# A change to a kernel

A Trainium2 kernel in Tile. Each change is traced through the code before it is run; then its result is given, and at the end why.

## The inputs

From the reference program:

~~~python
D_MODEL = 1024
BATCH = 1
SEQ = 512
DEPTH = 1
MEM_LEN = 256
MIX_WIDTH = 768
N_BRANCHES = 3
RNN_BLOCKS = 8
RNN_BLOCK = MIX_WIDTH // RNN_BLOCKS
RNN_CONV = 4
LRU_C = 8.0
GLA_HEADS = 4
GLA_DK = MIX_WIDTH // 2 // GLA_HEADS
GLA_DV = MIX_WIDTH // GLA_HEADS
GLA_LOW_RANK = 16
GLA_NORMALIZER = 16.0
GLA_CHUNK = 64
MEM_HEADS = 4
MEM_HEAD_DIM = MIX_WIDTH // MEM_HEADS
D_FF = 3 * D_MODEL
FFN_CONV = 3
EPS = 1e-6
IN_SPLITS = (MIX_WIDTH, GLA_HEADS * GLA_DK, GLA_HEADS * GLA_DK, GLA_HEADS * GLA_DV,
             GLA_HEADS * GLA_DV, GLA_LOW_RANK, MEM_HEADS * MEM_HEAD_DIM, N_BRANCHES * D_MODEL)
N_IN = sum(IN_SPLITS)
kernel_name = "hybrid_rglru_gla_memxattn_convffn"
~~~

The reference program's inputs, by name, type and shape:

~~~text
x: float32 [1, 512, 1024]
mem: float32 [1, 256, 1024]
norm_mix: float32 [1, 1024]
w_in: float32 [1, 1024, 6928]
rnn_conv_w: float32 [1, 4, 768]
rnn_conv_b: float32 [1, 768]
rg_w_a: float32 [1, 8, 96, 96]
rg_b_a: float32 [1, 8, 96]
rg_w_x: float32 [1, 8, 96, 96]
rg_b_x: float32 [1, 8, 96]
rg_lambda: float32 [1, 768]
gla_w_decay: float32 [1, 16, 384]
gla_b_decay: float32 [1, 384]
gla_norm: float32 [1, 768]
mem_norm: float32 [1, 1024]
w_mem_kv: float32 [1, 1024, 1536]
w_branch: float32 [1, 3, 768, 1024]
w_out: float32 [1, 1024, 1024]
norm_ffn: float32 [1, 1024]
w_up: float32 [1, 1024, 6144]
ffn_conv_w: float32 [1, 3, 6144]
ffn_conv_b: float32 [1, 6144]
w_down: float32 [1, 3072, 1024]
final_norm: float32 [1024]
~~~

## The kernel

This version passes the check below. Parts that the changes do not touch are left out, as marked.

~~~python
from contextlib import ExitStack
import concourse.bass as bass
import concourse.tile as tile
from concourse import mybir
from concourse._compat import with_exitstack
from concourse.masks import make_identity
F32 = mybir.dt.float32
F32R = mybir.dt.float32r
BF16 = mybir.dt.bfloat16
I32 = mybir.dt.int32
U8 = mybir.dt.uint8
AF = mybir.ActivationFunctionType
ALU = mybir.AluOpType
AX = mybir.AxisListType
PSUM = bass.MemoryType.PSUM
P = 128
D = 1024
KD = D // P
S = 512
NT = S // P
MEM = 256
NMT = MEM // P
MIX = 768
NM = MIX // P
H = 4
DK = 96
DV = 192
CH = 64
LOW = 16
KZ = 5 * LOW
FF = 3072
NF = FF // P
EPS = 1e-6
LRU_C = 8.0
NSLOT = 51
NWB = 4
AHEAD = 2
BRANCHES = (2, 0, 1)
NRAW = 3
HT = S // 2
NWARM = 9
C_GMIX = 0
C_CONVW, C_CONVB, C_BA, C_BX, C_LAM = 8, 40, 48, 56, 64
C_BDEC, C_GNORM, C_FCW, C_FCB = 72, 76, 82, 226
C_GMEM = 274
NPAR = 282
NB = 8
HALF = D // 2
@with_exitstack
def trunk(ctx: ExitStack, tc: tile.TileContext, x, xT, mem, memT, par, wdecay, wch, wv, wg, wmk,
          wmv, wrg, wbr, wout, wup, wdown, wdown2, gffn, gfin, out):
    nc = tc.nc
    pool = lambda name, bufs, **kw: ctx.enter_context(tc.tile_pool(name=name, bufs=bufs, **kw))
    const = pool("const", 1)
    wpool = pool("wpool", NWB)
    hpool = pool("hpool", 1)
    apool = pool("apool", NSLOT)
# ... lines 58 to 61 left out
    def nm(s):
        uid[0] += 1
        return f"{s}_{uid[0]}"
    def fslot(shape=(P, S)):
        return apool.tile(list(shape), F32, tag="s", name=nm("f"))
    def rslot(shape=(P, S)):
        return apool.tile(list(shape), F32R, tag="s", name=nm("r"))
    def mslot(dt=F32, shape=(P, S)):
        return hpool.tile(list(shape), dt, tag="m", name=nm("m"), bufs=8)
    def bank(shape=(P, S)):
        return psm.tile(list(shape), F32, tag="mm", name=nm("mm"))
    def sbank(shape=(P, S)):
        return pss.tile(list(shape), F32, tag="sm", name=nm("sm"))
    def stat(n, p=P):
        return small.tile([p, n], F32, tag=f"st{n}", name=nm("st"), bufs=12)
    def split(hi, lo, src, eng=None):
        nc.scalar.activation(hi, src, AF.Copy)
        return (eng or nc.vector).tensor_tensor(out=lo, in0=src, in1=hi.bitcast(F32), op=ALU.subtract)
    def mm3(ps, terms, first=True, last=True, more=False):
        seq = [p for a, b, c, d in terms for p in ((a, c), (a, d))] + [(b, c) for a, b, c, d in terms]
        for i, (l, r) in enumerate(seq):
            nc.tensor.matmul(ps, lhsT=l, rhs=r, start=first and i == 0,
                             stop=last and i == len(seq) - 1, skip_group_check=more)
    def rsqrt(v):
        n = v.shape[-1]
        y, h, t = stat(n), stat(n), stat(n)
        yi = y.bitcast(I32)
        nc.vector.tensor_scalar(out=yi, in0=v.bitcast(I32), scalar1=1, scalar2=None, op0=ALU.logical_shift_right)
        nc.vector.tensor_scalar(out=yi, in0=yi, scalar1=-1, scalar2=0x5F3759DF, op0=ALU.mult, op1=ALU.add)
        nc.vector.tensor_scalar(out=h, in0=v, scalar1=-0.5, scalar2=None, op0=ALU.mult)
        for _ in range(3):
            nc.vector.tensor_tensor(out=t, in0=y, in1=y, op=ALU.mult)
            nc.vector.tensor_tensor(out=t, in0=t, in1=h, op=ALU.mult)
            nc.vector.scalar_tensor_tensor(out=y, in0=t, scalar=1.5, in1=y, op0=ALU.add, op1=ALU.mult)
        return y
    def meansq(src, acc, width):
        junk = small.tile([P, src.shape[-1]], BF16, tag="junk", name=nm("junk"), bufs=2)
        return nc.scalar.activation(junk, src, AF.Square, scale=width ** -0.5, accum_out=acc)
    prog = []
    loads = []
    behind = {}
    def unit(dram, n, fn, parts=1, after=()):
        w = {}
        i = sum(1 for k, *_ in prog if k == "unit")
        def ready():
            w["w"] = fetch(dram, n, parts, after)
            for h in behind.get(i, ()):
                h()
        prog.append(("unit", [(AHEAD, ready)], lambda: fn(w["w"])))
    def made_unit(pre, fn):
        prog.append(("unit", pre, fn))
    def step(fn):
        prog.append(("step", [], fn))
    def weave(units, steps, lead=0):
        done, m = 0, max(1, len(units) - lead)
        for i, u in enumerate(units):
            unit(*u)
            upto = len(steps) * max(0, i + 1 - lead) // m
            for s in steps[done:upto]:
                step(s)
            done = max(done, upto)
        for s in steps[done:]:
            step(s)
    def fetch(dram, n, parts, after=()):
        p = dram.shape[0]
        raw = wpool.tile([p, n], F32, tag="raw", name=nm("raw"), bufs=NRAW)
        loads.append(nc.sync.dma_start(raw, dram))
        if parts in (1, 3):
            hi = wpool.tile([p, n], F32R, tag="whi", name=nm("whi"))
            lo = wpool.tile([p, n], F32R, tag="wlo", name=nm("wlo"))
# ... lines 132 to 141 left out
        def w(j, m):
            q, r = divmod(j, m // 2)
            return tuple(a[:, r * n // m:(r + 1) * n // m] for a in ts[q])
# ... lines 145 to 148 left out
        for v, (_, pre, _) in enumerate(units):
# ... lines 150 to 158 left out
    HB = D // 2
    prm = const.tile([P, NPAR], F32, name="prm")
    nc.sync.dma_start(prm[:, :KD], par[:, :KD])
    ident = const.tile([P, P], F32, name="ident")
    make_identity(nc, ident)
    ones = const.tile([P, P], F32, name="ones")
    nc.gpsimd.memset(ones, 1.0)
    warm = const.tile([P, P], F32, name="warm")
    nc.vector.memset(warm, 0.0)
    nc.scalar.activation(stat(1), warm[:, 0:1], AF.Exp)
    ps = sbank((P, P))
    for _ in range(NWARM):
        nc.tensor.matmul(ps, lhsT=warm, rhs=warm, start=True, stop=True)
    def col(c, p=P):
        return prm[:p, c:c + 1]
    def add_square(acc, a):
        sq = fslot(a.shape)
        nc.scalar.activation(sq, a, AF.Square, scale=D ** -0.5)
        if acc is not None:
            nc.vector.tensor_tensor(out=sq, in0=sq, in1=acc, op=ALU.add)
        return sq
    def mean_square(acc, n):
        ps, v = sbank((P, n)), stat(n)
        for t in range(n):
            nc.tensor.matmul(ps[:, t:t + 1], lhsT=acc[:, t * P:(t + 1) * P], rhs=ones[:, 0:1], start=True, stop=True)
        nc.vector.tensor_scalar(out=v, in0=ps, scalar1=EPS, scalar2=None, op0=ALU.add)
        return v
    def row_bcast(rstd, n):
        rb = sbank((P, n * P))
        for t in range(n):
            dg = small.tile([P, P], F32, tag="dg", name=nm("dg"), bufs=2)
            nc.vector.tensor_scalar(out=dg, in0=ident, scalar1=rstd[:, t:t + 1], scalar2=None, op0=ALU.mult)
            nc.tensor.matmul(rb[:, t * P:(t + 1) * P], lhsT=ones, rhs=dg, start=True, stop=True)
        o = fslot((P, n * P))
        nc.scalar.activation(o, rb, AF.Copy)
        return o
    def channel_major(w, ks, rhs, lo=0, hi=S, ps=None):
        ps = bank() if ps is None else ps
        mm3(ps[:, lo:hi], [w(k, ks) + tuple(r[:, lo:hi] for r in rhs(k)) for k in range(ks)])
        return ps
    def token_units(dram, n, lhs, nt, evac, nk=4):
        pst = []
        def fn(i, w):
            if i == 0:
                pst.extend(bank((P, n)) for _ in range(nt))
            for t in range(nt):
                mm3(pst[t], [(*lhs(2 * i + j, t), *w(j, 2)) for j in range(2)], i == 0, i == nk - 1)
                if i == nk - 1:
                    evac(t, pst[t])
        return [(dram[i], 2 * n, lambda w, i=i: fn(i, w)) for i in range(nk)]
    def token_held(dram, n, lhs, nt, evac, between=None, nk=4):
        ws = []
        def fn(i, w):
            ws.append(w)
            if i < nk - 1:
                return
            for t in range(nt):
                ps = bank((P, n))
                for c in range(nk):
                    mm3(ps, [(*lhs(2 * c + j, t), *ws[c](j, 2)) for j in range(2)], c == 0, c == nk - 1)
                    if c == 0 and t >= 2 and between is not None:
                        between(t - 2)
                evac(t, ps)
        return [(dram[i], 2 * n, lambda w, i=i: fn(i, w), 2) for i in range(nk)]
    def seven(src, n, np, lhs, pre, read, far=AHEAD, chained=False, more=6,
              late=(10, 7)):
        raw, w, banks = {}, {}, {}
        def load(q, p):
            raw[q, p] = [fslot((P, n)) for _ in range(2)]
            for j in range(2):
                loads.append(nc.sync.dma_start(raw[q, p][j], src(q, p)[:, j, :]))
        def add(to, q, p):
            for j in range(2):
                nc.gpsimd.dma_start(raw[to, p][j], src(q, p)[:, j, :], accum_op=ALU.add)
        def direct(q, p):
            raw[q, p] = wpool.tile([P, 2, n], F32, tag="raw", name=nm("raw"), bufs=NRAW)
            loads.append(nc.sync.dma_start(raw[q, p], src(q, p)))
        def ready(key, q, p):
            hi = wpool.tile([P, 2, n], F32R, tag="whi", name=nm("whi"))
            lo = wpool.tile([P, 2, n], F32R, tag="wlo", name=nm("wlo"))
            if isinstance(raw[q, p], list):
                for j in range(2):
                    split(hi[:, j, :], lo[:, j, :], raw[q, p][j])
            else:
                split(hi, lo, raw.pop((q, p)))
            w[key, p] = hi, lo
        def run(key, p):
            ws = w.pop((key, p))
            b = "b" if chained and key == "a1" else key[0]
            new = key in (("a1", "a2", "c1") if chained else ("a1", "b1", "c1"))
            for i in range(2):
                if new and p == 0:
                    banks[b, i] = bank((P, n))
                mm3(banks[b, i], [(*lhs(key, p, j, i), ws[0][:, j, :], ws[1][:, j, :]) for j in range(2)],
                    new and p == 0, p == np - 1, not new)
                if p == np - 1:
                    read(key, i, banks[b, i])
        steps = {
            "a1": ("B11", [(6, lambda p: load("B11", p))]),
            "a2": ("B21", [(far, lambda p: direct("B21", p))]),
            "c1": ("B11", [(more, lambda p: add("B11", "B12", p))]),
            "c2": ("B22", [(far, lambda p: direct("B22", p))]),
            "b1": ("B11", [(more, lambda p: add("B11", "B22", p))]),
            "b2": ("B12", [(late[0], lambda p: load("B12", p)), (late[1], lambda p: add("B12", "B22", p))]),
            "b3": ("B11", [(more, lambda p: add("B11", "B21", p))]),
        }
        us = []
        for key, (q, before) in steps.items():
            for p in range(np):
                us.append(([(m, lambda f=f, p=p: f(p)) for m, f in before] +
                           [(AHEAD, lambda key=key, q=q, p=p: ready(key, q, p))] +
                           [(m, lambda f=f, p=p: f(p)) for m, f in pre.get(key, ())],
                           lambda key=key, p=p: run(key, p)))
        return us
    def run(*parts):
        for p in parts:
            if isinstance(p, tuple):
                unit(*p)
            else:
                for v in p:
                    made_unit(*v) if isinstance(v, tuple) else step(v)
    def blend(us, fast, steps=()):
        for i, u in enumerate(us):
            unit(*u)
            for l, f in ((fast, lambda v: made_unit(*v)), (steps, step)):
                for v in l[len(l) * i // len(us):len(l) * (i + 1) // len(us)]:
                    f(v)
    hh = hpool.tile([P, KD, S], F32R, name="hh", tag="hh")
    hl = hpool.tile([P, KD, S], F32R, name="hl", tag="hl")
    xs = {"T": [mslot() for _ in range(KD)], "r": []}
    def x_split(ks):
        for k in ks:
            r, g, src = (rslot(), rslot()), col(C_GMIX + k), xs["T"][k]
            nc.scalar.activation(r[0], src, AF.Copy, scale=g)
            nc.vector.scalar_tensor_tensor(out=r[1], in0=src, scalar=g, in1=r[0].bitcast(F32),
                                           op0=ALU.mult, op1=ALU.subtract)
            xs["r"].append(r)
    def x_squares(ks):
        for k in ks:
            xs["acc"] = add_square(xs.get("acc"), xs["T"][k])
    def x_rstd():
        xs["rstd"] = r = rsqrt(mean_square(xs.pop("acc"), NT))
        xs["sc"], xs["nsc"] = (const.tile([P, NT], F32, name=n) for n in ("xsc", "xnsc"))
        nc.vector.tensor_scalar(out=xs["sc"], in0=r, scalar1=DV ** -0.5, scalar2=None, op0=ALU.mult)
        nc.vector.tensor_scalar(out=xs["nsc"], in0=r, scalar1=-DV ** -0.5, scalar2=None, op0=ALU.mult)
    def x_bcast():
        xs["rb"] = row_bcast(xs["rstd"], NT)
    def x_norm(k):
        f = xs["h", k] = fslot()
        nc.vector.scalar_tensor_tensor(out=f, in0=xs["T"][k], scalar=col(C_GMIX + k), in1=xs["rb"],
                                       op0=ALU.mult, op1=ALU.mult)
        split(hh[:, k, :], hl[:, k, :], f)
    mq = []
    def queries(ps):
        r = (rslot(), rslot())
        if len(mq) % 3 == 1:
            for q, own, other in zip(r, (slice(0, 64), slice(64, P)), (slice(64, P), slice(0, 64))):
                nc.scalar.activation(q[own], ps[own], AF.Copy)
                nc.vector.tensor_tensor(out=q[other], in0=ps[own], in1=q[own].bitcast(F32), op=ALU.subtract)
        else:
            split(*r, ps)
        mq.append(r)
    def start():
        n = 3
        raw = [wpool.tile([P, D], F32, tag="raw", name=nm("raw"), bufs=NRAW) for _ in range(n)]
        whi, wlo = ([[wpool.tile([P, D], F32R, tag=t, name=nm(t))] for _ in range(2)] + [[rslot(), rslot()]]
                    for t in ("whi", "wlo"))
        def w(a, u, k, m=1):
            j, k = divmod(k, KD // len(a[u]))
            return a[u][j][:, k * P:(k + m) * P]
# ... lines 329 to 340 left out
        ps = [bank() for _ in range(n)]
# ... lines 342 to 351 left out
    xn = [lambda k=k: x_norm(k) for k in range(KD)]
# ... lines 353 to 358 left out
    def mem_load(i):
        raw = wpool.tile([P, 4, MEM], F32, tag="raw", name=nm("raw"), bufs=NRAW)
        nc.sync.dma_start(raw, memT[:, 4 * i:4 * i + 4, :])
        def use():
            for j in range(4):
                r, g = rslot((P, 2, MEM)), col(C_GMEM + 4 * i + j)
                nc.scalar.activation(r[:, 0, :], raw[:, j, :], AF.Copy, scale=g)
                nc.vector.scalar_tensor_tensor(out=r[:, 1, :], in0=raw[:, j, :], scalar=g,
                                               in1=r[:, 0, :].bitcast(F32), op0=ALU.mult, op1=ALU.subtract)
                mT.append(r)
            for j in (0, 2):
                mst["acc"] = add_square(mst.get("acc"), raw[:, j:j + 2, :])
        use()
    def mem_rstd():
        with tc.high_priority():
            mem_rsqrt(mst.pop("acc"))
    def mem_rsqrt(acc):
        nc.vector.tensor_tensor(out=acc[:, 0, :], in0=acc[:, 0, :], in1=acc[:, 1, :], op=ALU.add)
        mst["r"] = rsqrt(mean_square(acc[:, 0, :], NMT))
    def mem_bcast():
        mst["rb"] = row_bcast(mst["r"], NMT)
    mk = []
    pending = []
    def key_unit(i):
        def fn(w):
            ps = bank((P, MEM))
            mm3(ps, [(*w(k, KD), mT[k][:, 0, :], mT[k][:, 1, :]) for k in range(KD)])
            pending.append((i, ps))
            while i >= 3 and pending:
                keys(*pending.pop(0))
        return wmk[i], D, fn
    def keys(i, ps):
        f = fslot((P, MEM))
        nc.vector.tensor_tensor(out=f, in0=ps, in1=mst["rb"], op=ALU.mult)
        if i % 3 != 1:
            r = rslot((P, 2, MEM))
            split(r[:, 0, :], r[:, 1, :], f)
            mk.append(r)
            return
        for own, other in ((slice(0, 64), slice(64, P)), (slice(64, P), slice(0, 64))):
            r = rslot((P, 2, MEM))
            nc.gpsimd.memset(r[other, 1, :].bitcast(F32), 0.0)
            split(r[own, 0, :], r[own, 1, :], f[own])
            nc.scalar.activation(r[other, 0, :], f[own], AF.Copy)
            mk.append(r)
    mvp = []
    def mem_values():
        mvp.extend([[[mslot(F32R, (P, 2, 256)) for j in range(2)] for pr in range(2)] for t in range(NMT)])
        for t in range(NMT):
            for pr in range(2):
                for j in range(2):
                    nc.gpsimd.memset(mvp[t][pr][j][:, 0, DV:].bitcast(F32), 0.0)
    def value_units(pr):
        def evac(t, ps):
            hi, lo = (m[:, :, 0:DV] for m in mvp[t][pr])
            src, g = ps.rearrange("p (a b) -> p a b", a=2), mst["r"][:, t:t + 1]
            nc.scalar.activation(hi, src, AF.Copy, scale=g)
            nc.vector.scalar_tensor_tensor(out=lo, in0=src, scalar=g, in1=hi.bitcast(F32),
                                           op0=ALU.mult, op1=ALU.subtract)
        return token_units(wmv[pr], 2 * DV, lambda k, t: tuple(mT[k][:, j, t * P:(t + 1) * P] for j in range(2)),
                           NMT, evac)
    behind[1] = [lambda: mem_load(0)]
    vu = value_units(0) + value_units(1)
    step(mem_rstd)
    ku = [key_unit(i) for i in range(NM)]
    weave(ku[:3], xn[2:4])
    step(mem_bcast)
    weave(ku[3:], xn[4:6])
    weave(vu[:2], xn[6:] + [mem_values])
    weave(vu[2:], [])
    hT = lambda k, t: (hh[:, k, t * P:(t + 1) * P], hl[:, k, t * P:(t + 1) * P])
    def proj_in(i, evac):
        return wch[i], D, lambda w: evac(channel_major(w, KD, lambda k: (hh[:, k, :], hl[:, k, :])))
    xr = [None] * NB
    def conv(src, b):
        f = fslot((DK, S))
        nc.scalar.activation(f, src, AF.Identity, scale=col(C_CONVW + 24 + b, DK), bias=col(C_CONVB + b, DK))
        for j in (2, 1, 0):
            n = 3 - j
            nc.vector.scalar_tensor_tensor(out=f[:, n:], in0=src[:, :S - n], scalar=col(C_CONVW + 8 * j + b, DK),
                                           in1=f[:, n:], op0=ALU.mult, op1=ALU.add)
        xr[b] = f
    qs, ks, zr = [], [], []
    dpool = pool("spill", 1, space=bass.MemoryType.DRAM)
    qk = [dpool.tile([DK, S], F32, tag=f"qk{i}", name=nm("qk")) for i in range(2 * H)]
    def piece(ps, i):
        b, r = divmod(i, 3)
        if r == 0:
            zr.append(fslot((DK, S)))
        nc.scalar.activation(zr[b][32 * r:32 * r + 32, :], ps[DK:P], AF.Copy)
        if r == 2:
            conv(zr[b], 4 + b)
    def rnn_evac(ps, i):
        conv(ps[:DK], i)
        piece(ps, i)
    def qk_evac(ps, i):
        f = fslot()
        nc.scalar.activation(f[:DK], ps[:DK], AF.Copy, scale=DK ** -0.5 if i < 4 else 1.0)
        nc.gpsimd.dma_start(qk[i], f[:DK])
        piece(ps, 4 + i)
    oc = []
    def attention(pr):
        probs, PT = [], [[None] * NMT for _ in range(2)]
        def scores(t):
            ps = sbank((P, 2, MEM))
            tk = slice(t * P, (t + 1) * P)
            for j in range(2):
                m, n = 3 * pr + 2 * j, 4 * pr + 3 * j
                mm3(ps[:, j, :], [(mq[m][0][:, tk], mq[m][1][:, tk], mk[n][:, 0, :], mk[n][:, 1, :])], True, False)
                q, k = mq[3 * pr + 1][j], mk[4 * pr + 1 + j]
                for i in range(2):
# ... lines 470 to 483 left out
        def flip(j):
            for mt in range(NMT):
                pt = sbank()
                for t in range(NT):
                    nc.tensor.transpose(pt[:, t * P:(t + 1) * P], probs[t][:, j, mt * P:(mt + 1) * P], ident)
                PT[j][mt] = (rslot(), rslot())
                split(*PT[j][mt], pt)
        def values(i):
            ps = sbank()
            mm3(ps, [(*(m.rearrange("p a b -> p (a b)")[:, c:c + P] for m in mvp[mt][pr]), *PT[j][mt])
                     for c, j in (((0, 0),), ((128, 0), (192, 1)), ((320, 1),))[i] for mt in range(NMT)])
            r = (rslot(), rslot())
            split(*r, ps)
            oc.append(r)
# ... lines 498 to 509 left out
        def gate(ps):
            g[0] = fslot()
            nc.scalar.activation(g[0], ps, AF.Sigmoid)
        def proj(w):
            pp = channel_major(w, NM, lambda k: acts[k])
            if n == BRANCHES[0]:
                merged.append(mslot())
                nc.vector.tensor_tensor(out=merged[d], in0=pp, in1=g[0], op=ALU.mult)
                return
            nc.vector.tensor_tensor(out=g[0], in0=pp, in1=g[0], op=ALU.mult)
            nc.vector.tensor_tensor(out=merged[d], in0=merged[d], in1=g[0], op=ALU.add)
            if n == BRANCHES[2]:
                r = (rslot(), rslot())
                split(*r, merged[d])
                mr.append(r)
        return [proj_in(18 + 8 * n + d, gate), (wbr[n, d], MIX, proj)]
    lsc, nsc = const.tile([P, NB], F32, name="lsc"), const.tile([P, NB], F32, name="nsc")
    def lru_rate():
        with tc.issue_after(lru["split"].ins):
            lru_rates()
# ... lines 530 to 548 left out
    def lru_split(b):
        lru["x", b] = (rslot((DK, S)), rslot((DK, S)))
        lru["split"] = split(*lru["x", b], xr[b])
    def lru_weights(g):
        return wrg[g], 8 * DK, lambda w: lru.__setitem__(("w", g), w), 2
    def lru_gates(b):
        w = lru["w", b // 4]
        for kind in range(2):
            ps = bank((DK, S))
            mm3(ps, [(*w(4 * kind + b % 4, 8), *lru["x", b])])
            lru[kind, b] = f = fslot((DK, S))
            nc.scalar.activation(f, ps, AF.Sigmoid, bias=col((C_BA, C_BX)[kind] + b, DK))
        del lru["x", b]
    def lru_decay(g):
        bs = range(4 * g, 4 * g + 4)
        for b in bs:
            lru["aw", b] = fslot((DK, S)), fslot((DK, S))
            nc.scalar.activation(lru["aw", b][0], lru[0, b], AF.Exp, scale=lsc[:DK, b:b + 1])
        for b in bs:
            r = lru[0, b]
            lru["last"] = nc.scalar.activation(r, r, AF.Tanh, scale=nsc[:DK, b:b + 1])
    def lru_square(b):
        a, w = lru["aw", b]
        nc.vector.tensor_tensor(out=w, in0=a, in1=a, op=ALU.mult)
        nc.vector.scalar_tensor_tensor(out=w, in0=w, scalar=1.0, in1=lru.pop((0, b)), op0=ALU.add, op1=ALU.mult)
    def lru_root(g):
        with tc.issue_after(lru["last"].ins):
            for i in range(4):
                w = lru["aw", 4 * g + i][1]
                nc.scalar.activation(w, w, AF.Sqrt)
    of = []
# ... lines 580 to 596 left out
    def lru_out(t):
        oa.append((rslot(), rslot()))
        split(*oa[t], of[t])
    gla = {}
    def decay_load():
        wy = gla["raw"] = fslot((KZ, H, DK))
        nc.gpsimd.memset(wy, 0.0)
        for c in range(0, KZ, 2 * LOW):
            nc.gpsimd.dma_start(wy[c:c + LOW], wdecay)
    each = lambda fn, bs: [lambda b=b: fn(b) for b in bs]
    lo, hi = range(4), range(4, 8)
    b2 = [u for d in range(KD) for u in branch(2, oc, d)]
# ... lines 609 to 618 left out
    HP = 2 * DV
# ... lines 620 to 622 left out
    chm = const.tile([DK, S], F32, name="chm")
    nc.gpsimd.memset(chm, 1.0)
    nc.gpsimd.memset(chm.rearrange("p (n c) -> p n c", c=P)[:, :, 0:1], 0.0)
    mki = const.tile([P, NT, P], U8, name="mki")
    def causal():
        msk = fslot((P, NT, P))
        nc.gpsimd.memset(msk, 1.0)
        nc.gpsimd.affine_select(out=msk, in_=msk, compare_op=ALU.is_ge, fill=0.0, base=0, pattern=[[0, NT], [1, P]],
                                channel_multiplier=-1)
        nc.vector.tensor_copy(mki, msk)
    hsum = {}
    def h_add(a, b, op, p):
        o = fslot((P, 2, HT))
        def piece(v, j):
            if not isinstance(v, tuple):
                return v[:, j, :]
            r, c = v
            return xs["h", 4 * c - 4 + 2 * p + j][:, (r - 1) * HT:r * HT]
        for j in range(2):
            nc.vector.tensor_tensor(out=o[:, j, :], in0=piece(a, j), in1=piece(b, j), op=op)
        return o
    def h_ready(key, p):
        a, hsum[key, p] = hsum[key, p], (rslot((P, 2, HT)), rslot((P, 2, HT)))
        split(*hsum[key, p], a)
    def h_sum1(p):
        hsum["c1", p] = gla["s1", p] = h_add((2, 1), (2, 2), ALU.subtract, p)
    def h_sum4(p):
        hsum["b2", p] = h_add((1, 1), (2, 1), ALU.subtract, p)
        b1 = hsum["b1", p] = h_add(gla.pop(("s1", p)), (1, 1), ALU.subtract, p)
        hsum["c2", p] = h_add((1, 2), b1, ALU.add, p)
    def h_lhs(key, p, j, i):
        tk = slice(i * P, (i + 1) * P)
        if (key, p) in hsum:
            return tuple(a[:, j, tk] for a in hsum[key, p])
        k = 2 * p + j + (4 if key in ("a2", "b3") else 0)
        t = 2 + i if key == "b3" else i
        return hh[:, k, t * P:(t + 1) * P], hl[:, k, t * P:(t + 1) * P]
    def v_read(key, i, ps):
        tt = nc.vector.tensor_tensor
# ... lines 662 to 673 left out
        elif key in ("c1", "c2"):
# ... lines 675 to 677 left out
        elif key in ("b1", "b2"):
# ... lines 679 to 686 left out
    def silu(t, hp):
        z = gla.pop(("z", t, hp))
        s = fslot((P, 2, DV))
        nc.scalar.activation(flat2(s), z, AF.Sigmoid)
        nc.vector.tensor_tensor(out=flat2(s), in0=flat2(s), in1=z, op=ALU.mult)
        sg[t][hp] = s
    def g_read(key, i, z):
        tt = nc.vector.tensor_tensor
        if key in ("a1", "a2"):
            d = gla[("g", i) if key == "a1" else ("z", i, 0)] = fslot((P, HP))
            nc.scalar.activation(d, z, AF.Copy)
        elif key in ("c1", "c2"):
            d = gla["z", i + 2 if key == "c1" else i, 1] = fslot((P, HP))
            tt(out=d, in0=z, in1=gla["g", i], op=ALU.subtract)
        elif key in ("b1", "b2"):
# ... lines 702 to 706 left out
    def v_fast():
        pre = {k: [(2, lambda p, k=k: h_ready(k, p))] for k in ("c1", "c2", "b1", "b2")}
        pre["c1"].append((6, h_sum1))
        pre["c2"].append((6, h_sum4))
        return seven(lambda q, p: wv[p, int(q[1]) - 1, int(q[2]) - 1], HP + LOW, 2, h_lhs,
                     pre, v_read, 4)
    def g_fast():
        return seven(lambda q, p: wg[p, int(q[1]) - 1, int(q[2]) - 1], HP, 2, h_lhs, {}, g_read, 4)
    def decay_weights():
        wy = gla.pop("raw")
        r = gla["wy"] = rslot((KZ, H, DK))
        nc.scalar.activation(r, wy, AF.Copy)
        lo = slice(4 * LOW, KZ)
        nc.vector.tensor_tensor(out=r[lo], in0=wy[lo], in1=r[lo].bitcast(F32), op=ALU.subtract)
    def decay_in():
        pz = sbank((KZ, S))
        for t in range(NT):
            nc.tensor.transpose(pz[:, t * P:(t + 1) * P], gla["zd"][:, t, :], ident)
        z = gla["z"] = rslot((KZ, S))
        nc.scalar.activation(z, pz, AF.Copy)
        lo = slice(2 * LOW, 3 * LOW)
        nc.vector.tensor_tensor(out=z[lo], in0=pz[lo], in1=z[lo].bitcast(F32), op=ALU.subtract)
    ea, gc = [], []
    def qk_back():
        for i in range(2 * H):
            f = fslot()
            nc.gpsimd.dma_start(f[:DK], qk[i])
            (qs if i < 4 else ks).append(f)
    def decay_logit(h):
        ps = sbank((DK, S))
        nc.tensor.matmul(ps, lhsT=gla["wy"][:, h, :], rhs=gla["z"], start=True, stop=True)
        b = col(C_BDEC + h, DK)
        f, m = fslot((DK, S)), fslot((DK, S))
        nc.scalar.activation(f, ps, AF.Abs, bias=b)
        nc.vector.tensor_scalar(out=m, in0=ps, scalar1=b, scalar2=0.0, op0=ALU.add, op1=ALU.min)
        ea.append(f)
        gc.append(m)
    def decay_log():
        for h in range(H):
            last = nc.scalar.activation(ea[h], ea[h], AF.Exp, scale=-1.0)
        with tc.issue_after(last.ins):
            for h in range(H):
                gla["last"] = nc.scalar.activation(ea[h], ea[h], AF.Ln, bias=1.0)
    IG = 1.0 / 16.0
    dec = const.tile([DK, H, NT], F32, name="dec")
    qi = []
    by_chunk = lambda a: a.rearrange("p (n c) -> p n c", c=P)
    at = lambda a, i: by_chunk(a)[:, :, i:i + 1].broadcast_to([DK, NT, P])
    def decay_sum(h):
        nc.vector.tensor_tensor(out=gc[h], in0=gc[h], in1=ea[h], op=ALU.subtract)
        g = ea[h]
        nc.vector.tensor_tensor_scan(out=g, data0=chm, data1=gc[h], initial=0.0, op0=ALU.mult, op1=ALU.add)
        nc.vector.tensor_tensor(out=by_chunk(gc[h]), in0=at(g, P - 1), in1=by_chunk(g), op=ALU.subtract)
    def decay_apply(h):
        g = ea[h]
        m, e, q2 = fslot((DK, S)), fslot((DK, S)), fslot((DK, S))
# ... lines 763 to 775 left out
    def k_end(t):
        ps = sbank((P, H, DK))
        for h in range(H):
            nc.tensor.transpose(ps[:, h, :], gc[h][:, t * P:(t + 1) * P], ident[:DK, :DK])
        kt.append(fslot((P, H, DK)))
        nc.scalar.activation(kt[t], ps, AF.Copy)
    sT = []
    def intra(h):
        ps = sbank((P, NT, P))
        for t in range(NT):
            tk = slice(t * P, (t + 1) * P)
            nc.tensor.matmul(ps[:, t, :], lhsT=ks[h][:DK, tk], rhs=qs[h][:DK, tk], start=True, stop=True)
        f = fslot((P, NT, P))
        nc.gpsimd.memset(f, 0.0)
        nc.vector.copy_predicated(f, mki, ps)
        sT.append(f)
    states = [[None] * NT for _ in range(2)]
    def state(n, hp):
        st = states[hp][n + 1] = fslot((DK, 2, DV))
        ps = sbank((DK, 2, DV))
        for j in range(2):
            nc.tensor.matmul(ps[:, j, :], lhsT=kt[n][:, 2 * hp + j, :], rhs=vt[n][hp][:, j, :],
                             start=True, stop=True)
        if n == 0:
            nc.vector.tensor_copy(st, ps)
            return
        for j in range(2):
            nc.vector.scalar_tensor_tensor(out=st[:, j, :], in0=states[hp][n][:, j, :],
                                           scalar=dec[:, 2 * hp + j, n:n + 1], in1=ps[:, j, :],
                                           op0=ALU.mult, op1=ALU.add)
    def gla_out(t, hp):
        ps = sbank((P, 2, DV))
# ... lines 808 to 820 left out
    def gla_norm(hp):
        tot = stat(2 * NT)
        nc.vector.tensor_scalar(out=tot, in0=gla["ss", hp], scalar1=EPS, scalar2=None, op0=ALU.add)
        y = rsqrt(tot)
        for t in range(NT):
            o = gla.pop(("o", t, hp))
            for j in range(2):
                g = sg[t][hp][:, j, :]
                nc.vector.scalar_tensor_tensor(out=g, in0=o[:, j, :], scalar=y[:, 2 * t + j:2 * t + j + 1], in1=g,
                                               op0=ALU.mult, op1=ALU.mult)
    ob = []
    def gla_flip(m):
        pt = sbank()
        for t in range(NT):
            nc.tensor.transpose(pt[:, t * P:(t + 1) * P], flat2(sg[t][m // 3])[:, (m % 3) * P:(m % 3 + 1) * P], ident)
        hi, lo = rslot(), rslot()
        gn = col(C_GNORM + m)
        nc.scalar.activation(hi, pt, AF.Copy, scale=gn)
        nc.vector.scalar_tensor_tensor(out=lo, in0=pt, scalar=gn, in1=hi.bitcast(F32), op0=ALU.mult, op1=ALU.subtract)
        ob.append((hi, lo))
    step(causal)
    step(decay_weights)
    gates = {}
    def hold(n, d, fn=AF.Sigmoid):
        def evac(ps):
            gates[n, d] = fslot()
            nc.scalar.activation(gates[n, d], ps, fn)
        return proj_in(18 + 8 * n + d, evac)
    def late_gate(n, d):
        nc.scalar.activation(gates[n, d], gates[n, d], AF.Sigmoid)
    def held(n, acts, d):
        return wbr[n, d], MIX, lambda w: branch(n, acts, d, gates.pop((n, d)))[1][2](w)
    g0, p0 = [hold(0, d) for d in range(KD)], [held(0, oa, d) for d in range(KD)]
    g1 = [hold(1, d, AF.Copy if d < 2 else AF.Sigmoid) for d in range(KD)]
    tiles, heads, vf, gf = range(NT), range(H), v_fast(), g_fast()
    run(g0[0], each(lru_scan, [6]), vf[:2], each(lru_scan, [7]), g0[1], each(lru_out, range(3)), vf[2:4],
        each(lru_out, range(3, NM)), g0[2], vf[4:6], p0[0], vf[6:10], p0[1], vf[10:])
    run(gf[:4], p0[2], [decay_in] + each(decay_logit, range(2)), gf[4:10], g0[3], each(decay_logit, range(2, H)),
        gf[10:])
    weave(g0[4:], [decay_log] + each(decay_sum, heads) + [qk_back])
    weave(p0[3:] + g1[:2], each(decay_apply, heads))
    for u, steps in zip(g1[2:], (
            each(k_end, tiles) + each(intra, heads),
            [lambda n=n, hp=hp: state(n, hp) for n in range(2) for hp in range(2)] +
            [lambda t=t: silu(t, 0) for t in tiles],
            [lambda hp=hp: state(2, hp) for hp in range(2)] + [lambda t=t: gla_out(t, 0) for t in tiles],
            [lambda: gla_norm(0)] + [lambda t=t: gla_out(t, 1) for t in tiles] + [lambda t=t: silu(t, 1) for t in tiles],
            each(gla_flip, range(3)) + [lambda: gla_norm(1)] + [lambda d=d: late_gate(1, d) for d in range(2)],
            each(gla_flip, range(3, 6)))):
        weave([u], steps)
    weave([held(1, ob, d) for d in range(KD)], [])
    x2 = [[None, None] for _ in range(NT)]
    def residual(j):
        for t in range(NT):
            x2[t][j] = mslot()
            nc.sync.dma_start(x2[t][j], x[t * P:(t + 1) * P, j * HB:(j + 1) * HB])
    gb = {}
    def gain_rows(src):
        for j in range(2):
            gb[j] = fslot()
            with tc.issue_after(loads[-1].ins):
                nc.sync.dma_start(gb[j], src[:, j * HB:(j + 1) * HB])
    msq, queue, late = {}, [], []
    behind_norm = []
    def down_units(wd, acts, after, between=None, left=None, nk=4):
        def evac(t, ps, c):
            with tc.issue_after(queue.pop()) if queue else ExitStack():
                add = nc.vector.tensor_tensor(out=x2[t][c], in0=x2[t][c], in1=ps, op=ALU.add)
            while late:
                with tc.issue_after(add.ins):
                    late.pop()()
            if c == 0:
                msq[t] = stat(2)
            sq = meansq(x2[t][c], msq[t][:, c:c + 1], D)
            if c == 1 and t == NT - 1:
                behind_norm[:1] = [sq]
            if c == 1:
                after(t)
            elif left is not None:
                left(t)
        lhs = lambda k, t: tuple(a[:, t * P:(t + 1) * P] for a in acts(k))
        add = lambda c: lambda t, ps: evac(t, ps, c)
        return token_units(wd[0], HB, lhs, NT, add(0), nk) + token_held(wd[1], HB, lhs, NT, add(1), between, nk)
    def rstd(t):
        tot, ss = stat(1), msq.pop(t)
        nc.vector.scalar_tensor_tensor(out=tot, in0=ss[:, 0:1], scalar=EPS, in1=ss[:, 1:2], op0=ALU.add, op1=ALU.add)
        return rsqrt(tot)
    def normed(t, j, y):
        xn = fslot()
        behind_norm[1:] = [nc.vector.scalar_tensor_tensor(out=xn, in0=x2[t][j], scalar=y, in1=gb[j],
                                                          op0=ALU.mult, op1=ALU.mult)]
        return xn
    h2, h2f = {}, {}
    def norm2(t):
        y = rstd(t)
        h2["xn", t] = [normed(t, j, y) for j in range(2)]
    def norm2_flip(t):
        if t == 0:
            h2["h"] = hpool.tile([P, KD, S], F32R, name="h2h", tag="hh")
            h2["l"] = hpool.tile([P, KD, S], F32R, name="h2l", tag="hl")
        xn, pts = h2.pop(("xn", t)), []
# ... lines 922 to 938 left out
    h2k = lambda k: (h2["h"][:, k, :], h2["l"][:, k, :])
    def up_evac(ps, f):
        a = fslot()
        nc.scalar.activation(a, ps, AF.Identity, scale=col(C_FCW + 96 + f), bias=col(C_FCB + f))
        for j in (1, 2):
            nc.vector.scalar_tensor_tensor(out=a[:, j:], in0=ps[:, :S - j], scalar=col(C_FCW + 48 * (2 - j) + f),
                                           in1=a[:, j:], op0=ALU.mult, op1=ALU.add)
        return a
    uph = {}
    def up_done(ps, i, half, keep):
        uph[half] = up_evac(ps, NF * half + i)
        if half:
            up_mix(uph[0], uph[1], i, keep)
    def up_mix(a, b, i, keep):
        nc.scalar.activation(a, a, AF.Gelu_apprx_tanh)
        nc.vector.tensor_tensor(out=a, in0=a, in1=b, op=ALU.mult)
        keep(i, a)
    def up_units(tiles, keep, early=0):
        us = []
        first = []
        for n in range(2 * len(tiles)):
            i, half = tiles[n // 2], n % 2
            if n < early:
                def fn(w, n=n):
                    first.append((w, channel_major(w, KD, h2k, 0, S // 2)))
                    if n != 1:
                        norm2_flip(2 + n // 2)
                    if n == early - 1:
                        for m, (v, ps) in enumerate(first):
                            channel_major(v, KD, h2k, S // 2, S, ps)
                            up_done(ps, tiles[m // 2], m % 2, keep)
                us.append((wup[NF * half + i], D, fn, 2 if n < 2 else 1))
            else:
                us.append((wup[NF * half + i], D,
                           lambda w, i=i, half=half: up_done(channel_major(w, KD, h2k), i, half, keep),
                           1, behind_norm if early else ()))
        return us
    h2s = {}
    def h2_sums(p):
        sub, add = ALU.subtract, ALU.add
        a11, a12, a21, a22 = (h2f.pop((r, c, p)) for r in range(2) for c in range(2))
        s2 = fslot((P, 2, HT))
        tt = nc.vector.tensor_tensor
        tt(out=a22, in0=a21, in1=a22, op=sub)
        tt(out=s2, in0=a22, in1=a11, op=sub)
        tt(out=a12, in0=a12, in1=s2, op=add)
        h2s.update({("c1", p): a22, ("c2", p): a12, ("b1", p): s2, ("b2", p): (a11, a21)})
    def h2_sum3(p):
        a11, a21 = h2s["b2", p]
        nc.vector.tensor_tensor(out=a11, in0=a11, in1=a21, op=ALU.subtract)
        h2s["b2", p] = a11
    def h2_ready(key, p):
        if key == "b2":
            h2_sum3(p)
        f, h2s[key, p] = h2s[key, p], (rslot((P, 2, HT)), rslot((P, 2, HT)))
        split(*h2s[key, p], f)
    def h2_part(key, k):
        if key in ("a1", "a2", "b3"):
            at = slice(None), k if key == "a1" else 4 + k, slice(HT, S) if key == "b3" else slice(0, HT)
            return h2["h"][at], h2["l"][at]
        return tuple(a[:, k % 2, :] for a in h2s[key, k // 2])
    def up_fast(i, keep):
        src = lambda q: wup[NF * (int(q[2]) - 1) + i][:, HB * (int(q[1]) - 1):HB * int(q[1])]
        raw, w, st = {}, {}, {}
        def load(q):
            raw[q] = fslot()
            loads.append(nc.sync.dma_start(raw[q], src(q)))
        def ready(key, q, more=None):
            w[key] = rslot(), rslot()
            split(*w[key], raw[q])
            if more:
                add(q, more)
        def add(q, more):
            nc.gpsimd.dma_start(raw[q], src(more), accum_op=ALU.add)
        def run(key):
            if key == "a1":
                st["x"], st["o"] = bank((P, HT)), (fslot(), fslot())
            elif key in ("a2", "c1"):
                st[key] = sbank((P, HT))
            ps = st["c1" if key[0] == "c" else "a2" if key == "a2" else "x"]
            hi, lo = w.pop(key)
            k = range(KD // 2)
            mm3(ps, [(*(a[:, j * P:(j + 1) * P] for a in (hi, lo)), *h2_part(key, j)) for j in k],
                key in ("a1", "a2", "c1"), True, key not in ("a1", "a2", "c1"))
            (g, v), tt = st["o"], nc.vector.tensor_tensor
            one, two = slice(0, HT), slice(HT, S)
            if key in ("a1", "c1", "c2", "b3"):
                o = {"a1": g[:, one], "c1": v[:, two], "c2": v[:, one], "b3": g[:, two]}[key]
                nc.scalar.activation(o, ps, AF.Copy)
            elif key == "a2":
                tt(out=g[:, one], in0=g[:, one], in1=ps, op=ALU.add)
            else:
                o = v[:, one if key == "b1" else two]
                tt(out=o, in0=o, in1=ps, op=ALU.subtract)
            if key == "b3":
                up_mix(*(up_evac(a, NF * half + i) for half, a in enumerate((g, v))), i, keep)
        pre = {
            "a1": [(10, lambda: load("B11")), (5, lambda: ready("a1", "B11", "B12"))],
            "a2": [(7, lambda: load("B21")), (3, lambda: ready("a2", "B21"))],
            "c1": [(3, lambda: ready("c1", "B11", "B22"))],
            "c2": [(6, lambda: load("B22")), (3, lambda: ready("c2", "B22"))],
            "b1": [(2, lambda: ready("b1", "B11", "B21"))],
            "b2": [(10, lambda: load("B12")), (7, lambda: add("B12", "B22")), (1, lambda: ready("b2", "B12"))],
            "b3": [(2, lambda: ready("b3", "B11"))],
        }
        return {key: (p, lambda key=key: run(key)) for key, p in pre.items()}
    def down_s3(i):
        a = acts[i]
        nc.vector.tensor_tensor(out=a[:, HT:], in0=a[:, :HT], in1=a[:, HT:], op=ALU.subtract)
    def down_fast(np):
        a_in, a_sp = {}, {}
        sub, add = ALU.subtract, ALU.add
        def parts(p):
            for key, odd, r in (("a1", 0, 0), ("b2", 0, 1), ("a2", 1, 0), ("b3", 1, 1)):
                a_in[key, p] = [acts[4 * p + 2 * j + odd][:, r * HT:(r + 1) * HT] for j in range(2)]
        def sum2(p):
            s2 = a_in["b1", p] = fslot((P, 2, HT))
            for j in range(2):
                nc.vector.scalar_tensor_tensor(out=s2[:, j, :], in0=a_in["b2", p][j], scalar=-1.0, in1=a_in["b3", p][j],
                                               op0=ALU.mult, op1=sub)
        def sum1(p):
            a_in["c1", p] = a_in["a1", p]
            for j, a in enumerate(a_in["a1", p]):
                nc.vector.tensor_tensor(out=a, in0=a, in1=a_in["b1", p][:, j, :], op=add)
        def sum4(p):
            a_in["c2", p] = a_in["a2", p]
            for j, a in enumerate(a_in["a2", p]):
                nc.vector.tensor_tensor(out=a, in0=a, in1=a_in["b1", p][:, j, :], op=add)
        def act_ready(key, p):
            hi, lo = rslot((P, 2, HT)), rslot((P, 2, HT))
            a = a_in[key, p]
            if isinstance(a, list):
                for j in range(2):
                    split(hi[:, j, :], lo[:, j, :], a[j])
            else:
                split(hi, lo, a)
            a_sp[key, p] = hi, lo
        def put(t, c, src, op=ALU.add):
            nc.vector.tensor_tensor(out=x2[t][c], in0=x2[t][c], in1=src, op=op)
        def read(key, i, ps):
            put(*{"a1": (i, 0, ps), "a2": (i, 0, ps), "c1": (2 + i, 1, ps), "c2": (i, 1, ps), "b1": (i, 1, ps, sub),
                  "b2": (2 + i, 1, ps, sub), "b3": (2 + i, 0, ps)}[key])
        pre = {k: [(2, lambda p, k=k: act_ready(k, p))] for k in ("a1", "a2", "c1", "c2", "b1", "b2", "b3")}
        pre["a1"].append((3, parts))
        pre["a2"].append((np - 1, sum2))
        pre["c1"].append((np - 1, sum1))
        pre["c2"].append((np, sum4))
        return seven(lambda q, p: wdown[p, int(q[1]) - 1, int(q[2]) - 1], HB, np,
                     lambda key, p, j, i: tuple(a[:, j, i * P:(i + 1) * P] for a in a_sp[key, p]), pre, read,
                     chained=True, more=6, late=(9, 6))
    def final_left(t):
        b = stat(1)
        nc.vector.tensor_scalar(out=b, in0=msq[t][:, 0:1], scalar1=EPS, scalar2=None, op0=ALU.add)
        if t == 0:
            nc.scalar.activation(stat(1), b, AF.Sqrt)
        xg = fslot()
        nc.gpsimd.tensor_tensor(out=xg, in0=x2[t][0], in1=gb[0], op=ALU.mult)
        lefts[t] = b, xg
# ... lines 1097 to 1106 left out
        def right():
            xr = fslot()
            nc.vector.scalar_tensor_tensor(out=xr, in0=x2[t][1], scalar=y, in1=gb[1], op0=ALU.mult, op1=ALU.mult)
            nc.sync.dma_start(out[t * P:(t + 1) * P, HB:], xr)
        nc.scalar.activation(xl, xl, AF.Copy, scale=y)
# ... lines 1112 to 1118 left out
    def whole(i, a):
        acts[i] = a
    def halves(i):
        a, acts[i] = acts[i], (rslot(), rslot())
        split(*acts[i], a)
# ... lines 1124 to 1142 left out
        run([u], [lambda i=i: halves(i)])
# ... lines 1144 to 1149 left out
    def rows(a):
        return a.reshape(a.shape[0] // P, P, a.shape[1]).transpose(1, 0, 2)
    def chan(a):
        n = a.shape[1] // P
        return rows(a).reshape(P, -1, n, P).transpose(2, 0, 1, 3).reshape(n, P, -1)
    def tok(a, c):
        n = a.shape[1] // c
        return rows(a).reshape(P, 4, 2, n, c).transpose(3, 1, 0, 2, 4).reshape(n, 4, P, 2 * c)
    def quarters(a):
        c = a.shape[1] // 2
        return a.reshape(2, 2, 2, P, 2, c).transpose(1, 0, 4, 3, 2, 5)
    def cols(a):
        return a.reshape(-1, P).T
# ... lines 1163 to 1168 left out
    wch = chan(np.concatenate([mq, *ext, gate], axis=1))
    def blocks(a):
        return a.reshape(NB, DK).T
# ... lines 1172 to 1201 left out
def kernel(**inputs):
# ... lines 1203 to 1207 left out
    for name, a in _layouts(np, inputs).items():
        a = np.ascontiguousarray(a)
        arrays[f"in_{name}"] = a
        args.append(nc.dram_tensor(f"in_{name}", a.shape, F32, kind="ExternalInput").ap())
    args.append(nc.dram_tensor("out", (S, D), F32, kind="ExternalOutput").ap())
# ... lines 1213 to 1217 left out
~~~

## The check

Each version is built for the chip and then run in the instruction-level simulator with its race detector on. The run must end, and the outputs must be finite and agree with the reference within bounds. A version can fail by a data race, a semaphore race, a deadlock, NaN or inf, wrong values, a read of memory that it has not written, or a refusal by the build. The simulator fills memory that was never written with NaN and refuses most reads of bytes that still belong to an earlier tile. Tile gives a tile its slot at its first write; tiles of one tag take their slots in the order in which the code first writes them, while other ready work may be reordered; a deadlock over slots is found when the kernel is built.

## Change 1, to the kernel above

~~~diff
--- before.py
+++ after.py
@@ -283,6 +283,50 @@
             for l, f in ((fast, lambda v: made_unit(*v)), (steps, step)):
                 for v in l[len(l) * i // len(us):len(l) * (i + 1) // len(us)]:
                     f(v)
+    def halved(src, part, done, head=5):
+        raw, w, st = {}, {}, {}
+        def load(q):
+            raw[q] = fslot()
+            loads.append(nc.sync.dma_start(raw[q], src(q)))
+        def ready(key, q, more=None):
+            w[key] = rslot(), rslot()
+            split(*w[key], raw[q])
+            if more:
+                add(q, more)
+        def add(q, more):
+            nc.gpsimd.dma_start(raw[q], src(more), accum_op=ALU.add)
+        def run(key):
+            if key == "a1":
+                st["x"], st["o"] = bank((P, HT)), (fslot(), fslot())
+            elif key in ("a2", "c1"):
+                st[key] = sbank((P, HT))
+            ps = st["c1" if key[0] == "c" else "a2" if key == "a2" else "x"]
+            hi, lo = w.pop(key)
+            k = range(KD // 2)
+            mm3(ps, [(*(a[:, j * P:(j + 1) * P] for a in (hi, lo)), *part(key, j)) for j in k],
+                key in ("a1", "a2", "c1"), True, key not in ("a1", "a2", "c1"))
+            (g, v), tt = st["o"], nc.vector.tensor_tensor
+            one, two = slice(0, HT), slice(HT, S)
+            if key in ("a1", "c1", "c2", "b3"):
+                o = {"a1": g[:, one], "c1": v[:, two], "c2": v[:, one], "b3": g[:, two]}[key]
+                nc.scalar.activation(o, ps, AF.Copy)
+            elif key == "a2":
+                tt(out=g[:, one], in0=g[:, one], in1=ps, op=ALU.add)
+            else:
+                o = v[:, one if key == "b1" else two]
+                tt(out=o, in0=o, in1=ps, op=ALU.subtract)
+            if key == "b3":
+                done(g, v)
+        pre = {
+            "a1": [(head + 5, lambda: load("B11")), (head, lambda: ready("a1", "B11", "B12"))],
+            "a2": [(7, lambda: load("B21")), (3, lambda: ready("a2", "B21"))],
+            "c1": [(3, lambda: ready("c1", "B11", "B22"))],
+            "c2": [(6, lambda: load("B22")), (3, lambda: ready("c2", "B22"))],
+            "b1": [(2, lambda: ready("b1", "B11", "B21"))],
+            "b2": [(10, lambda: load("B12")), (7, lambda: add("B12", "B22")), (1, lambda: ready("b2", "B12"))],
+            "b3": [(2, lambda: ready("b3", "B11"))],
+        }
+        return {key: (p, lambda key=key: run(key)) for key, p in pre.items()}
     hh = hpool.tile([P, KD, S], F32R, name="hh", tag="hh")
     hl = hpool.tile([P, KD, S], F32R, name="hl", tag="hl")
     xs = {"T": [mslot() for _ in range(KD)], "r": []}
@@ -853,12 +897,26 @@
     g0, p0 = [hold(0, d) for d in range(KD)], [held(0, oa, d) for d in range(KD)]
     g1 = [hold(1, d, AF.Copy if d < 2 else AF.Sigmoid) for d in range(KD)]
     tiles, heads, vf, gf = range(NT), range(H), v_fast(), g_fast()
+    def gates_fast(d):
+        def done(*gs):
+            for i, g in enumerate(gs):
+                nc.scalar.activation(g, g, AF.Sigmoid)
+                gates[0, d + i] = g
+        def part(key, k):
+            if key in ("a1", "a2", "b3"):
+                at = slice(None), k if key == "a1" else 4 + k, slice(HT, S) if key == "b3" else slice(0, HT)
+                return hh[at], hl[at]
+            return tuple(a[:, k % 2, :] for a in hsum[key, k // 2])
+        return halved(lambda q: wch[17 + d + int(q[2])][:, HB * (int(q[1]) - 1):HB * int(q[1])], part, done, 7)
     run(g0[0], each(lru_scan, [6]), vf[:2], each(lru_scan, [7]), g0[1], each(lru_out, range(3)), vf[2:4],
         each(lru_out, range(3, NM)), g0[2], vf[4:6], p0[0], vf[6:10], p0[1], vf[10:])
-    run(gf[:4], p0[2], [decay_in] + each(decay_logit, range(2)), gf[4:10], g0[3], each(decay_logit, range(2, H)),
+    run(gf[:4], p0[2], [decay_in] + each(decay_logit, range(2)), gf[4:10], g0[7], each(decay_logit, range(2, H)),
         gf[10:])
-    weave(g0[4:], [decay_log] + each(decay_sum, heads) + [qk_back])
-    weave(p0[3:] + g1[:2], each(decay_apply, heads))
+    f, g = gates_fast(3), gates_fast(5)
+    run([f["a1"], f["c1"], g["a1"], g["c1"], decay_log], g1[0], each(decay_sum, range(2)),
+        [f["a2"], g["a2"], f["c2"], g["c2"]], each(decay_sum, range(2, H)), [f["b1"], g["b1"]], g1[1], [qk_back],
+        [f["b2"], g["b2"], f["b3"], g["b3"]])
+    weave(p0[3:], each(decay_apply, heads))
     for u, steps in zip(g1[2:], (
             each(k_end, tiles) + each(intra, heads),
             [lambda n=n, hp=hp: state(n, hp) for n in range(2) for hp in range(2)] +
@@ -998,50 +1056,9 @@
             return h2["h"][at], h2["l"][at]
         return tuple(a[:, k % 2, :] for a in h2s[key, k // 2])
     def up_fast(i, keep):
-        src = lambda q: wup[NF * (int(q[2]) - 1) + i][:, HB * (int(q[1]) - 1):HB * int(q[1])]
-        raw, w, st = {}, {}, {}
-        def load(q):
-            raw[q] = fslot()
-            loads.append(nc.sync.dma_start(raw[q], src(q)))
-        def ready(key, q, more=None):
-            w[key] = rslot(), rslot()
-            split(*w[key], raw[q])
-            if more:
-                add(q, more)
-        def add(q, more):
-            nc.gpsimd.dma_start(raw[q], src(more), accum_op=ALU.add)
-        def run(key):
-            if key == "a1":
-                st["x"], st["o"] = bank((P, HT)), (fslot(), fslot())
-            elif key in ("a2", "c1"):
-                st[key] = sbank((P, HT))
-            ps = st["c1" if key[0] == "c" else "a2" if key == "a2" else "x"]
-            hi, lo = w.pop(key)
-            k = range(KD // 2)
-            mm3(ps, [(*(a[:, j * P:(j + 1) * P] for a in (hi, lo)), *h2_part(key, j)) for j in k],
-                key in ("a1", "a2", "c1"), True, key not in ("a1", "a2", "c1"))
-            (g, v), tt = st["o"], nc.vector.tensor_tensor
-            one, two = slice(0, HT), slice(HT, S)
-            if key in ("a1", "c1", "c2", "b3"):
-                o = {"a1": g[:, one], "c1": v[:, two], "c2": v[:, one], "b3": g[:, two]}[key]
-                nc.scalar.activation(o, ps, AF.Copy)
-            elif key == "a2":
-                tt(out=g[:, one], in0=g[:, one], in1=ps, op=ALU.add)
-            else:
-                o = v[:, one if key == "b1" else two]
-                tt(out=o, in0=o, in1=ps, op=ALU.subtract)
-            if key == "b3":
-                up_mix(*(up_evac(a, NF * half + i) for half, a in enumerate((g, v))), i, keep)
-        pre = {
-            "a1": [(10, lambda: load("B11")), (5, lambda: ready("a1", "B11", "B12"))],
-            "a2": [(7, lambda: load("B21")), (3, lambda: ready("a2", "B21"))],
-            "c1": [(3, lambda: ready("c1", "B11", "B22"))],
-            "c2": [(6, lambda: load("B22")), (3, lambda: ready("c2", "B22"))],
-            "b1": [(2, lambda: ready("b1", "B11", "B21"))],
-            "b2": [(10, lambda: load("B12")), (7, lambda: add("B12", "B22")), (1, lambda: ready("b2", "B12"))],
-            "b3": [(2, lambda: ready("b3", "B11"))],
-        }
-        return {key: (p, lambda key=key: run(key)) for key, p in pre.items()}
+        def done(g, v):
+            up_mix(*(up_evac(a, NF * half + i) for half, a in enumerate((g, v))), i, keep)
+        return halved(lambda q: wup[NF * (int(q[2]) - 1) + i][:, HB * (int(q[1]) - 1):HB * int(q[1])], h2_part, done)
     def down_s3(i):
         a = acts[i]
         nc.vector.tensor_tensor(out=a[:, HT:], in0=a[:, :HT], in1=a[:, HT:], op=ALU.subtract)
~~~

### Trace

1. Inventory, in diff order.
   - Hunk 1 adds `halved(src, part, done, head=5)`: tag "s" slots for `raw`, `w` and `st["o"]`, one `bank` for "x", and one `sbank` each for "a2" and "c1".
   - Hunk 2 adds `gates_fast(d)`, which reads `wch[17 + d + int(q[2])]`, `hh`, `hl` and `hsum`, and fills `gates[0, d]` and `gates[0, d + 1]`. It swaps `g0[3]` for `g0[7]`, drops `g0[4:]`, interleaves `f` and `g` units with `decay_log`, `decay_sum`, `qk_back`, `g1[0]` and `g1[1]`, and leaves `weave(p0[3:], ...)`.
   - Hunk 3 makes `up_fast` a caller of `halved`.

2. Hunk 3. The moved body is the old one, with `h2_part` as `part` and `up_mix(...)` as `done`. `head` defaults to 5, so "a1" keeps leads 10 and 5. This hunk changes nothing in what is issued.

3. Are the weight indices right? `proj_in(18 + 8 * n + d, ...)` with n = 0 puts gate d in tile 18+d. For d = 3, q[2] = 1 gives 21 and q[2] = 2 gives 22, which are gates 3 and 4. For d = 5 they are 23 and 24, gates 5 and 6. Gate 7 comes from `g0[7]`, and gates 0 to 2 from earlier units. All of `p0[3:]` finds its entry in `gates`. The column slice 0:512 or 512:1024 selects channel blocks 0–3 or 4–7, as `w(k, KD)` does.

4. Are the operands right? `hsum["c1"]` is A21−A22, `"b1"` is c1−A11, `"c2"` is A12+b1 and `"b2"` is A11−A21, matching `h2_sums` and `h2_sum3`. `hsum[key, k // 2][:, k % 2, :]` for k = 0..3 covers p = 0, 1 and both j. `h_ready` has already replaced the sums by split pairs. The weights run B11, +B12, +B22, +B21 in place, each add following the split that reads the earlier value. In stored values "x" after b3 is C21, and v is C12 and C22. No wrong value follows.

5. PSUM. The "x" banks of f and g live from a1 to b3, with `g1[0]` and `g1[1]` needing one more at a time. In the small pool `f["c1"]` and `g["c1"]` are held until their c2, and `f["a2"]` comes before `f["c2"]`, so three `sbank` buffers are needed. The pool sizes are in lines left out; this stays open.

6. Slots of tag "s": `NSLOT = 51`. Which tiles now live longer? `hsum` holds 4 keys × 2 p × 2 = 16 slots. Before the change their last readers were the gf units, so c1's four were free after `gf[5]`, c2's after `gf[7]`, and all after `gf[11]`. Now `part` reads all 16 again, c1's in `f["c1"]` and `g["c1"]`, which follow all of gf. So none of the 16 is free when gf ends.

7. What else is live when gf has ended and `g["c1"]` has not run?
   - `oa`: 6 × 2 rslots = 12, read by `p0[3:]` later.
   - `ea` and `gc`: 4 + 4 = 8 from `decay_logit`, all issued before `gf[10:]`.
   - z: `silu` pops ("z", t, hp) for 4 t × 2 hp, all after this point. Six are printed as `fslot((P, HP))` (a2, c1, c2); the last two are in lines left out of `g_read`. Count 8.
   - `gates[0, 7]`: 1.
   Sum with `hsum`: 16 + 12 + 8 + 8 + 1 = 45.

8. `vt` is read by `state` and `gla_out` later: 8 tiles of [P, 2, 192] F32, 1,536 bytes each. Their allocation is in lines left out. Can they be outside tag "s"? Per partition:
   - tag "s" 51 × 2,048 = 104,448;
   - `hh` and `hl` 32,768;
   - tag "m" 8 × 2,048 = 16,384, all eight taken by `merged` at this time;
   - wpool raw 3 × 4,096 plus whi and wlo 8 × 4,096 = 45,056.

   That is 198,656 bytes. The Trainium skill's SBUF page gives about 208 KiB usable, leaving about 14,200. `prm` 1,128, `ident`, `ones`, `warm` and `mki` 512 each, `chm` 2,048, `junk` 2,048 and `dg` 1,024 take 8,296. About 5,900 remain, less than the 12,288 that `vt` needs. A tile of 2,048 bytes holds one 1,536-byte piece. The room points to `vt` taking 8 slots of tag "s", giving 53.

9. Does a count over 51 necessarily block? Not always: a pending first write only stalls if other work frees a slot. In the old code around `gf[4]`, the B12 raws and the `decay_logit` outputs could exceed 51, but c1 needed no new "s" slot (its weights are in wpool) and freed four. The old weave held 12 + 8 + 8 + 8 + 5 gates + 8 for `qk_back` = 49 at most, inside 51. So counting `vt` in tag "s" agrees with the passing version.

10. In the new code, what could free a slot?
    - `hsum` c1 waits for `g["c1"]`, whose weights `w[key] = rslot(), rslot()` are tag "s" tiles made at unit 0, after every z in code order.
    - `oa` waits for `p0[3:]`, after b3 of both f and g.
    - `ea` and `gc` wait for `decay_sum` and `decay_apply`, and `gc` for `k_end` too; `decay_sum` works in place and frees none.
    - z waits for `silu`, whose `s = fslot(...)` is a later first write in the same tag.
    - `vt` waits for `gla_out`, after `state`, which needs `kt` slots from `k_end`, later still.

    Every release stands behind a first write that comes after the 53.

11. The new leads add to this. With `f["a1"]` as unit 0, f and g load B11 at −12 and −10, `f["a1"]` and `g["a1"]` split at −7 and −5, B21 loads at −2 and −1, and `f["c1"]` splits at −2. The four raws and g c1's pair must coexist with the held set: 45 + 4 + 2 = 51 even without `vt`, every slot taken. With `vt` it is 59. First writes of one tag follow code order, so later tiles cannot go round the block.

12. Other suspicions. In `done`, `activation(g, g, AF.Sigmoid)` works elementwise in place on an SBUF tile, legal for ScalarE. DMA accumulates are issued from `nc.gpsimd`, as the skill's DMA page requires, and Tile orders those into B11 after the splits. Both tiles in `st["o"]` are fully written by b3. No race or unwritten read appears.

13. Weighing. Arithmetic and indices close. The prolonged life of the 16 `hsum` slots overfills tag "s" before the first reader that could release any, and no release is independent of a later first write. The unseen home of `vt` is the remaining doubt, and the small PSUM pool is a second possible cause of the same kind. The forecast is a slot deadlock found at the build.

Verdict before the run: it deadlocks (chance of passing: 24 in 100).

### Result

The version deadlocked.

~~~text
DeadlockException: Deadlock detected!
Tile m_977_4810 (needed by I-4811, InstDMACopy from kernel.py::934) is waiting for a slot of tag 'm' of pool 'hpool' (bufs=8); all of that tag's slots are held by m_375_1878, m_395_1966, m_420_2066, m_434_2140, m_453_2224, m_475_2320, m_501_2423, m_510_2493.
Tile raw_766_3842 (needed by I-3843, InstDMACopy from kernel.py::128) is waiting for a slot of tag 'raw' of pool 'wpool' (bufs=3); all of that tag's slots are held by raw_716_3533, raw_742_3704, raw_763_3821.
Tile whi_701_3423 (needed by I-3425, InstActivation from kernel.py::78) is waiting for a slot of tag 'whi' of pool 'wpool' (bufs=4); all of that tag's slots are held by whi_665_3240, whi_669_3260, whi_687_3353, whi_689_3373.
Tile f_673_3282 (needed by I-3283, InstTensorTensor from kernel.py::744) is waiting for a slot of tag 's' of pool 'apool' (bufs=51); all of that tag's slots are held by f_558_2716, f_559_2727, f_585_2829, f_586_2837, f_600_2910, f_601_2918, f_611_2952, f_612_2953, f_617_2980, f_618_2981, f_630_3079, f_631_3090, f_638_3125, f_639_3133, f_650_3177, f_651_3185, f_655_3197, f_660_3230, f_661_3231, f_663_3236, f_664_3237, f_671_3266, f_672_3274, r_537_2648, r_538_2649, r_539_2652, r_540_2653, r_541_2656, r_542_2657, r_551_2693, r_552_2694, r_560_2732, r_561_2733, r_562_2736, r_563_2737, r_564_2740, [cut]
If the tiles on a line above must be live at the same time, raise bufs= for their tag or give some of them another tag.
  line 1230, in kernel: with tile.TileContext(nc) as tc:
~~~

## Trying a fix

Steps 6 to 10 found the cycle. `f_673`, from the failing version's line 744, is the `c1` output in `g_read`; all 51 slots are held. Likely counts are 16 for `hsum`, 12 for `oa` and 8 for `vt`. The `m`, `raw` and `whi` waits follow. Fast gates must precede `gf`, with `p0[3:]` releasing `oa` there.

~~~diff
--- before.py
+++ after.py
@@ -908,14 +908,12 @@
                 return hh[at], hl[at]
             return tuple(a[:, k % 2, :] for a in hsum[key, k // 2])
-        return halved(lambda q: wch[17 + d + int(q[2])][:, HB * (int(q[1]) - 1):HB * int(q[1])], part, done, 7)
+        return halved(lambda q: wch[17 + d + int(q[2])][:, HB * (int(q[1]) - 1):HB * int(q[1])], part, done)
     run(g0[0], each(lru_scan, [6]), vf[:2], each(lru_scan, [7]), g0[1], each(lru_out, range(3)), vf[2:4],
         each(lru_out, range(3, NM)), g0[2], vf[4:6], p0[0], vf[6:10], p0[1], vf[10:])
-    run(gf[:4], p0[2], [decay_in] + each(decay_logit, range(2)), gf[4:10], g0[7], each(decay_logit, range(2, H)),
-        gf[10:])
     f, g = gates_fast(3), gates_fast(5)
-    run([f["a1"], f["c1"], g["a1"], g["c1"], decay_log], g1[0], each(decay_sum, range(2)),
-        [f["a2"], g["a2"], f["c2"], g["c2"]], each(decay_sum, range(2, H)), [f["b1"], g["b1"]], g1[1], [qk_back],
-        [f["b2"], g["b2"], f["b3"], g["b3"]])
-    weave(p0[3:], each(decay_apply, heads))
+    run(p0[2], list(f.values()), p0[3], p0[4], g0[7], p0[7], list(g.values()), p0[5], p0[6])
+    run(gf[:4], [decay_in] + each(decay_logit, range(2)), gf[4:10], each(decay_logit, range(2, H)), gf[10:])
+    weave(g1[:1], [decay_log] + each(decay_sum, heads) + [qk_back])
+    weave(g1[1:2], each(decay_apply, heads))
     for u, steps in zip(g1[2:], (
             each(k_end, tiles) + each(intra, heads),
~~~

Before `gf` the base is 16 `hsum`, 12 `oa`, likely 8 `vt`, `wy` and `zd`: 38, leaving 13. Running the two fast blocks one after the other needs at most about as many, counting the preloads of `gf`. All 12 `oa` slots are free before `gf` writes its outputs, and `hsum` ends inside `gf`. The tight count, left-out temporaries and small PSUM pool are the risks, though one block holds one `sbank` at a time. Chance of passing: 76 in 100.

The patched version passed the check.

The pass confirms that running the fast gates before `gf`, and `p0[3:]` with them, clears the slot deadlock; it was not run on a chip. It does not prove the counts, and `vt` in tag "s" is inferred from left-out lines. The patch also returns `head` to 5, which starts the first load and split of each block two units later; the pass does not separate that from the new order. "must precede" is too strong: the pass shows that this order is enough, not that no other order is. The patch cures the fault for the check. It gives up interleaving `f` with `g` and with the decay steps.

## Why change 1 failed

The rule comes from the check above: tiles of one tag get slots in code order, so a release that stands behind a later first write cannot help a blocked one.

In the passing kernel `gf` held the last reads of `hsum`, so each key's four slots came back as its `gf` units finished, and `gates_fast.part` took that away. `oa` was held through `gf` there too, and the early returns of `hsum` made room for it.

On a chip. The build stops while the instructions are being ordered, so no program exists and nothing reaches a chip.

The trace in hindsight. The forecast was right. Steps 6 and 10 decided it: `hsum` outlives `gf`, and its new readers stand behind later first writes.

Step 9 is false in "c1 needed no new "s" slot": `g_read` takes `fslot((P, HP))` twice for "c1", once per i. Steps 7 and 11 tallied the state after `gf`, with all 8 z; the build stopped earlier, at a "c1" or "c2" z, so those totals were never reached. The 53 of steps 8 and 10 rests on the same tally.

Step 8 placed `vt` in tag "s" by inference from left-out lines, and the message does not name it. The patched version keeps both fast blocks and passes, so the small PSUM pool holds one block at a time. Step 5's doubt about the interleaved order stays open.

To carry over. When a change adds a late reader to tiles that share a slot tag, recount the held slots from the old last reader onward. Check each first write in between, including tiles made in read-out callbacks such as `g_read`.
